# A change to a kernel

A Trainium2 kernel in raw Bass. Each change is traced through the code before it is run; then its result is given, and at the end why.

## The inputs

From the reference program:

~~~python
D_MODEL = 1024
BATCH = 1
SEQ = 256
DEPTH = 2
DEC_BATCH = 8
DEC_SEQ = 4
PAST_LEN = 256
PAGE_SIZE = 128
POOL_WIDTH = D_MODEL // 4
POOL_WINDOWS = (2, 4, 8, 16)
POOL_GROUPS = len(POOL_WINDOWS)
POOL_GROUP_WIDTH = POOL_WIDTH // POOL_GROUPS
POOL_BUF = max(POOL_WINDOWS) - 1
CONV_WIDTH = D_MODEL // 4
CONV_K = 31
CONV_BUF = CONV_K - 1
ATT_HEADS = 4
ATT_HEAD_DIM = D_MODEL // 8
ATT_WIDTH = ATT_HEADS * ATT_HEAD_DIM
ROT_DIM = ATT_HEAD_DIM // 4
ROPE_THETA = 500000.0
MOBA_BLOCK = 256
MOBA_TOPK = 3
MOBA_QUERY_ROWS = 128
MIX_WIDTH = POOL_WIDTH + CONV_WIDTH + ATT_WIDTH
IN_WIDTH = POOL_WIDTH + 2 * CONV_WIDTH + 3 * ATT_WIDTH
N_MEM = 256
MEM_HEADS = 4
MEM_HEAD_DIM = D_MODEL // MEM_HEADS
D_FF = ((8 * D_MODEL // 3 + 127) // 128) * 128
EPS = 1e-6
kernel_name = 'hybrid_pool_conv_moba_decoder_step'
~~~

The reference program's inputs, by name, type and shape:

~~~text
x_prompt: float32 [1, 256, 1024]
x_sample: float32 [8, 4, 1024]
cache_att_k: float32 [2, 20, 128, 4, 128]
cache_att_v: float32 [2, 20, 128, 4, 128]
cache_mem_k: float32 [2, 8, 256, 4, 256]
cache_mem_v: float32 [2, 8, 256, 4, 256]
state_pool: float32 [2, 8, 15, 256]
state_conv: float32 [2, 8, 30, 256]
page_table: int32 [8, 2]
mem_prompt: float32 [1, 256, 1024]
ln_ffn1: float32 [2, 1024]
w_ffn1_in: float32 [2, 1024, 5632]
w_ffn1_out: float32 [2, 2816, 1024]
ln_mix: float32 [2, 1024]
w_in: float32 [2, 1024, 2304]
pool_w: float32 [2, 4, 64, 64]
pool_scale: float32 [2, 256]
conv_dw_w: float32 [2, 31, 256]
conv_dw_b: float32 [2, 256]
conv_ln_g: float32 [2, 256]
conv_ln_b: float32 [2, 256]
conv_pw_w: float32 [2, 256, 256]
conv_pw_b: float32 [2, 256]
att_q_norm: float32 [2, 128]
att_k_norm: float32 [2, 128]
w_out: float32 [2, 1024, 1024]
ln_cross: float32 [2, 1024]
ln_mem: float32 [2, 1024]
w_cq: float32 [2, 1024, 1024]
w_ckv: float32 [2, 1024, 2048]
cq_norm: float32 [2, 256]
ck_norm: float32 [2, 256]
w_co: float32 [2, 1024, 1024]
ln_ffn2: float32 [2, 1024]
w_ffn2_in: float32 [2, 1024, 5632]
w_ffn2_out: float32 [2, 2816, 1024]
~~~

## The kernel

This version passes the check below. Parts that the changes do not touch are left out, as marked.

~~~python
from contextlib import ExitStack
import numpy as np
import concourse.bass as bass
from concourse import mybir
F32 = mybir.dt.float32
F32R = mybir.dt.float32r
I32 = mybir.dt.int32
ACT = mybir.ActivationFunctionType
ALU = mybir.AluOpType
AX = mybir.AxisListType
P = 128
D_MODEL, SEQ, DEPTH, SAMPLES, NEW, PAST, PAGE = 1024, 256, 2, 8, 4, 256, 128
TS = SAMPLES * NEW
T = SEQ + TS
KD = D_MODEL // P
D_FF = ((8 * D_MODEL // 3 + 127) // 128) * 128
KF = D_FF // P
POOL_W, CONV_W, HEADS, DH = 256, 256, 4, 128
ATT_W = HEADS * DH
WINDOWS = (2, 4, 8, 16)
PBUF, CONV_K = max(WINDOWS) - 1, 31
CBUF = CONV_K - 1
N_MEM, MDH = 256, 256
PAGES = PAST // PAGE
ROPE_DIM, THETA = DH // 4, 500000.0
EPS = 1e-6
MASKED = -1e30
PX = PBUF + SEQ + SAMPLES * (PBUF + NEW)
CX = CBUF + SEQ + SAMPLES * (CBUF + NEW)
ROWS = SAMPLES * HEADS * NEW
COLS = {}
# ... lines 32 to 35 left out
N_CONST = _at
PROWS = {}
# ... lines 38 to 43 left out
N_PROWS = _at
PARAMS_BY_POOL = ("conv_dw_w", "conv_dw_b", "conv_ln_g", "conv_ln_b", "conv_pw_b")
PARAMS_BY_ACT = tuple(_n for _n in PROWS if _n not in PARAMS_BY_POOL)
CX_ORDER = []
# ... lines 48 to 50 left out
MIX_ORDER = (["state_in"] + ["win"] * 6 + ["qk_stat", "win"] + ["qk_root"] * 4 + ["win"] + ["rope"] * 2 + ["att_k"] + ["rope"] * 2 + ["att_s", "att_k", "att_s"]
             + ["att_k"] * 2 + ["win"] + ["att_k"] * 2 + ["att_pt"] * 2 + ["att_k"] * 2 + ["tok"] * 3 + ["pool", "state_out"]
             + ["att_o"] * 2 + ["pw", "att_so"])
WIN_COLUMNS = (1, 2, 3, 4, 5, 6, 0, 7, 8)
UNITS, TURNS = {}, {}
# ... lines 56 to 65 left out
N_UNITS = _u
RING_UNITS = N_UNITS + N_UNITS % 2
N_TURNS = _t
assert N_TURNS % 2 == 0
ROPE_ORDER = (0, 2, 1, 3)
FIRST = 0
UNIT = 2048
OUT_PARTS = (8, 8, KF - 16)
def shape_constants():
    c = np.zeros((P, N_CONST), np.float32)
    def put(name, a):
        c[:a.shape[0], COLS[name][0]:COLS[name][0] + a.shape[1]] = a
# ... lines 78 to 86 left out
    inv, first = np.zeros((P, 2), np.float32), np.zeros((P, 2, max(WINDOWS)), np.float32)
    for g, win in enumerate(WINDOWS):
        rows = slice(64 * (g % 2), 64 * (g % 2) + 64)
# ... lines 90 to 101 left out
def trunk_kernel(nc, a, o):
    with ExitStack() as ctx:
        cursor = [nc.sbuf_base + (-nc.sbuf_base) % 64]
        def at(name, shape, dt, offset):
            return nc.alloc_sbuf_tensor_at(name, [P, *shape], dt, offset=offset)
        def region(n_elems):
            start = cursor[0]
            cursor[0] += 4 * n_elems
            cursor[0] += (-cursor[0]) % 32
            return start
        def sb(name, shape, dt=F32):
            return at(name, shape, dt, region(int(np.prod(shape))))
# ... lines 114 to 166 left out
        win_a = at("win_a", [PX], F32, kt_at + 8192)
        win_b = at("win_b", [PX], F32, kt_at + 8192 + 1696)
        win_c = at("win_c", [PX], F32, kt_at + 8192 + 2 * 1696)
# ... lines 170 to 177 left out
        def az(name, shape):
            start = zpos[0]
            zpos[0] += (4 * int(np.prod(shape)) + 31) // 32 * 32
            assert zpos[0] <= arena + 8 * KF * T, name
            return at(name, shape, F32, start)
# ... lines 183 to 187 left out
        pxt = az("pool_ext", [2, PX])
# ... lines 189 to 201 left out
        G = ctx.enter_context(nc.psum_tensor("pairs", [P, 2, 2, 512], F32))
        M = ctx.enter_context(nc.psum_tensor("fixed", [P, 4, 512], F32))
        SCORES, STAT, OUTS, NEWS = 0, 1, 2, 3
        def sem(name):
            return ctx.enter_context(nc.semaphore(name))
# ... lines 207 to 222 left out
        pooled, fresh_ready = sem("pooled"), sem("fresh_ready")
        kv_landed = [sem(f"kv_landed{i}") for i in range(4)]
        conv_new_done = sem("conv_new_done")
# ... lines 226 to 229 left out
        r_ready, pool_in, y_rounded = sem("r_ready"), sem("pool_in"), sem("y_rounded")
# ... lines 231 to 242 left out
        sp_passed, pool_passed, pe_passed = sem("sp_passed"), sem("pool_passed"), sem("pe_passed")
        x_sample_rows = mem_kt[0:TS, 1, 0:4, :].rearrange("p k c -> p (k c)")
        def cc(name, parts=P):
            return const[0:parts, COLS[name][0]:COLS[name][1]]
        ident = cc("ident")
        def par(L, name, k=0):
            r = PROWS[name][0] + k
            return prm_all[:, L, r:r + 1]
        def ap(t, offset, dims, parts=P, part0=0):
            full = t[part0:part0 + parts]
            return bass.AP(tensor=full.tensor, offset=full.offset + offset, ap=[[full.ap[0][0], parts], *dims])
        def into_row(h):
            at_h = COLS["pick"][0] + KD - 1 - h
            return const[:, at_h:at_h + KD]
        def from_row(h):
            return ap(const, COLS["ident"][0] + h, [[0, P]], KD)
        def conv_new(c):
            return cxt[:, c, CBUF + SEQ:].rearrange("p (b r) -> p b r", b=SAMPLES)
        sm = lambda i, n=1: small[:, i:i + n]
        eps = sm(0)
        def pool_diff(c):
            return pool_d[:, c, :]
        def diagonal(c):
            return ap(diag, c * SAMPLES * HEADS * TS, [[HEADS * TS + NEW, SAMPLES], [TS, HEADS], [1, NEW]])
        def spread_q(dve, att):
            for d in range(1 if att else 2):
                src = ap(z, (0 if att else d * T) + SEQ, [[NEW, SAMPLES], [T if att else 2 * T, HEADS], [1, NEW]])
                last = dve.tensor_copy(diagonal(d), src)
            last.then_inc(q_diag_ready, 1)
        def spread_p(dve):
            for c in range(2):
                ins = dve.tensor_copy(diagonal(c), M[:, SCORES, c * P:(c + 1) * P].rearrange("p (h b t) -> p b h t", h=HEADS, b=SAMPLES))
            return ins
        def head_rows(h):
            return slice(TS * h, TS * h + TS)
        def normalise_probs(dve, L, exp_sem, exp_value, tile, parts, done):
            dve.wait_ge(exp_sem, exp_value)
            dve.reciprocal(sm(48, 8), sm(24, 8))
            dve.drain()
            for h in range(HEADS):
                for c, s in enumerate(parts):
                    dve.tensor_scalar(tile[:, h, s], tile[:, h, s], sm(48 + 2 * h + c), None, ALU.mult).then_inc(done, 1)
        def raw_value(L, i, u):
            per_layer = RING_UNITS // 2 - (u % 2) * (RING_UNITS - N_UNITS)
            return 32 * (L * per_layer + i + u // 2 + 1)
        def half_value(L, i, u, half):
            return L * (2 * RING_UNITS) + i * 4 + (2 * u + half + 1)
        def half_inc(u, half):
            return 1 + (2 * (RING_UNITS - N_UNITS) if (u == N_UNITS - 1 and half) else 0)
        def turn_value(L, i, t):
            return L * N_TURNS + i * 2 + (t + 1)
        def passed(L, i, t):
            return turn_value(L, i, t) + 2
# ... lines 296 to 308 left out
        def chunks_of(u):
            for f in ("f1out", "f2out"):
                if UNITS[f] <= u < UNITS[f] + 12:
                    return OUT_PARTS[(u - UNITS[f]) % 3]
            return 8
        def kv_slot(n):
            return n % 2 + (2 if n >= SAMPLES and n % 4 >= 2 else 0)
        def by_act(mem, n):
            return not mem and (2 <= n < SAMPLES + 2 or n in (SAMPLES + 4, SAMPLES + 5))
        def kv_sem(mem, n):
            return act_landed[n % 2] if by_act(mem, n) else kv_landed[kv_slot(n)]
        def kv_value(L, mem, n):
            sizes = [(m, i, PAGES - (PAGES - 1) * m) for m in (False, True) for i in range(2 * SAMPLES) if kv_sem(m, i) is kv_sem(mem, n)]
            done = sum(size for m, i, size in sizes if (m, i) <= (mem, n))
            return L * (16 * sum(size for *_, size in sizes)) + 16 * done
        def page_numbers(eng, n):
            return [eng.value_load(pages[0:1, i:i + 1], min_val=0, max_val=a["cache_att_k"].shape[1] - 1)
                    for i in range((n % SAMPLES) * PAGES, (n % SAMPLES + 1) * PAGES)]
        def load_pages(eng, L, n, numbers):
            cache = a["cache_att_k"] if n < SAMPLES else a["cache_att_v"]
            tile = (att_v2 if kv_slot(n) >= 2 else att_kv)[:, n % 2]
            for c, which in enumerate(numbers):
                eng.dma_start(tile[:, c, :], cache[L, bass.ds(which, 1), :, :, :].rearrange("o p h d -> p (o h d)")
                              ).then_inc(kv_sem(False, n), 16)
        def load_params(eng, names, landed):
            for name in names:
                r, n = PROWS[name]
                src = a[name]
                if name == "conv_dw_w":
                    src = src.rearrange("l j (c p) -> (j c) l p", p=P)
                else:
                    src = src.rearrange("l (c p) -> c l p", p=P)
                eng.dma_start(param_rows[r:r + n, :, :], src).then_inc(landed, 16)
        block = ctx.enter_context(nc.Block())
        @block.sync
        def _(sp):
# ... lines 345 to 347 left out
            def load(L, i, u, src, nk=8, gates=False):
                sp.wait_ge(lo_ready, half_value(L, i, u, 1))
                sp.sem_inc(sp_passed, 1)
                dst = raw[:, u % 2, 0:nk * 256]
                if gates:
                    dst = dst.rearrange("p (k g c) -> p k g c", g=2, c=P)
                    for g in range(2):
                        sp.dma_start(dst[:, :, g, :], src[:, :, g, :]).then_inc(raw_landed[u % 2], 16)
                else:
                    sp.dma_start(dst.rearrange("p (k c) -> p k c", c=256), src).then_inc(raw_landed[u % 2], 32)
            def ffn_in(L, name, w):
                v = w.rearrange("l (k p) (g m c) -> l m p k g c", p=P, g=2, c=P)
                for j in range(2):
                    load(L, FIRST, UNITS[name] + j, v[L, j], gates=True)
                if L == 0 and name == "f1in":
                    sp.dma_start(const[:, P:], a["shape_constants"][:, P:]).then_inc(const_landed, 16)
                    sp.dma_start(rows_in[:, 1, :, :], a["mem_prompt"].rearrange("o (c p) d -> p (o c) d", p=P)).then_inc(mem_landed, 16)
                    sp.dma_start(pages[:, :], a["page_table"].rearrange("(o b) c -> o (b c)", o=1)).then_inc(pages_landed, 16)
                with sp.Fori(1, KF // 2) as i:
                    for j in range(2):
                        load(L, i, UNITS[name] + j, v[L, i * 2 + j], gates=True)
            def ffn_out(L, name, w):
                v = w.rearrange("l (k p) (m c) -> l m p k c", p=P, c=256)
                for m in range(4):
                    for n, nk in enumerate(OUT_PARTS):
                        load(L, 0, UNITS[name] + 3 * m + n, v[L, m, :, 8 * n:8 * n + nk, :], nk)
            def square(L, name, w, order):
                v = w.rearrange("l (k p) (m c) -> l m p k c", p=P, c=256)
                for n, m in enumerate(order):
                    load(L, 0, UNITS[name] + n, v[L, m])
# ... lines 378 to 387 left out
            for m in range(4):
                s = slice(2 * m * P, 2 * (m + 1) * P)
                sp.wait_ge(rows_ready, m + 1)
                sp.dma_start(o["y_prompt"].rearrange("o (c p) d -> p (o c) d", p=P)[:, :, s], y_rows[:, 0:2, s]).then_inc(final_landed, 16)
                sp.wait_ge(sample_rows_ready, m + 1)
                sp.dma_start(o["y_sample"].rearrange("b t d -> (b t) d")[:, s], y_rows[0:TS, 2, s]).then_inc(final_landed, 16)
            sp.wait_ge(final_landed, 128)
        @block.gpsimd
        def _(pool):
            pool.memset(ones[:, :], 1.0).then_inc(fills_done, 1)
            pool.memset(eps, EPS).then_inc(fills_done, 1)
            pool.memset(diag[:, :, :, :], 0.0).then_inc(fills_done, 1)
            pool.memset(pool_w[:, :, :], 0.0).then_inc(fills_done, 1)
            load_params(pool, PARAMS_BY_POOL, rows_landed)
            pool.dma_start(o["s_pool"][:, :, 0:PBUF - NEW, :], a["state_pool"][:, :, NEW:PBUF, :]).then_inc(carry_landed, 16)
            pool.dma_start(o["s_conv"][:, :, 0:CBUF - NEW, :], a["state_conv"][:, :, NEW:CBUF, :]).then_inc(carry_landed, 16)
            pool.wait_ge(pages_landed, 16)
            pool.wait_ge(fills_done, 4)
            pool.wait_ge(start_taken, 6)
            pool.wait_ge(const_landed, 16)
            def pooling(c):
                def add(out, a, b):
                    return pool.tensor_tensor(out, a, b, ALU.add)
                e = pxt[:, c, :]
                low, high = slice(0, 64), slice(64, P)
                inv = cc("inv_win")[:, c:c + 1]
                first = cc("inv_first").rearrange("p (c t) -> p c t", c=2)[:, c, :]
                w, w0 = slice(PBUF, PX), slice(PBUF, PBUF + max(WINDOWS))
                add(win_a[:, 1:], e[:, 1:], e[:, :-1])
                pool.drain()
                if c == 0:
                    sums = win_a, win_b
                    add(win_b[high, 3:], win_a[high, 3:], win_a[high, 1:-2])
                else:
                    sums = win_c, win_a
                    add(win_b[:, 3:], win_a[:, 3:], win_a[:, 1:-2])
                    pool.drain()
                    add(win_c[:, 7:], win_b[:, 7:], win_b[:, 3:-4])
                    pool.drain()
                    add(win_a[high, 15:], win_c[high, 15:], win_c[high, 7:-8])
                pool.drain()
                for g, s in zip(sums, (low, high)):
                    pool.tensor_scalar(pool_diff(c)[s, w], g[s, w], inv[s, :], None, ALU.mult)
                pool.drain()
                for g, s in zip(sums, (low, high)):
                    pool.tensor_tensor(pool_diff(c)[s, w0], g[s, w0], first[s, :], ALU.mult)
                pool.drain()
                ins = pool.tensor_tensor(pool_diff(c)[:, w], pool_diff(c)[:, w], e[:, w], ALU.subtract)
                pool.drain()
                return ins
            for L in range(DEPTH):
                pool.wait_ge(mixer_idle, L + 1)
                for g in range(4):
                    s = slice(64 * (g % 2), 64 * (g % 2) + 64)
                    pool.dma_start(pool_w[s, g // 2, s], a["pool_w"][L, g]).then_inc(mixer_params, 16)
                pool.dma_start(pw_w[:, :, :], a["conv_pw_w"][L].rearrange("(k p) c -> p k c", p=P)).then_inc(mixer_params, 16)
                pool.dma_start(ck_gain[:, :], a["ck_norm"][L].partition_broadcast(P)).then_inc(mixer_params, 16)
                pool.dma_start(pool_rows[0:120, :], a["state_pool"][L].rearrange("b r c -> (b r) c")).then_inc(states_in, 16)
                pool.dma_start(conv_rows[0:120, :, :], a["state_conv"][L].rearrange("(n b) r c -> (b r) n c", n=2)).then_inc(states_in, 16)
                for n in range(2):
                    load_pages(pool, L, n, page_numbers(pool, n))
                pool.wait_ge(pool_in, L + 1)
                pool.sem_inc(pool_passed, 1)
                for c in range(2):
                    pooling(c)
                pool.sem_inc(pooled, 1)
                for c in range(2):
                    windows = ap(cxt, c * CX + CBUF + SEQ, [[CBUF + NEW, SAMPLES], [1, NEW], [1, CONV_K]])
                    taps = ap(prm_all, L * N_PROWS + PROWS["conv_dw_w"][0] + c, [[0, SAMPLES], [0, NEW], [2, CONV_K]])
                    products = ap(tap_products, 0, [[NEW * CONV_K, SAMPLES], [CONV_K, NEW], [1, CONV_K]])
                    pool.tensor_tensor(products, windows, taps, ALU.mult)
                    pool.drain()
                    left = CONV_K
                    while left > 1:
                        half = (left + 1) // 2
                        first = ap(tap_products, 0, [[CONV_K, TS], [1, left - half]])
                        pool.tensor_tensor(first, first, ap(tap_products, half, [[CONV_K, TS], [1, left - half]]), ALU.add)
                        pool.drain()
                        left = half
                    pool.tensor_scalar(conv_acc[:, c, SEQ:T], ap(tap_products, 0, [[CONV_K, TS]]), par(L, "conv_dw_b", c), None, ALU.add)
                    pool.drain()
                pool.sem_inc(conv_new_done, 1)
                for b in (2, 3, 6, 7):
                    numbers = page_numbers(pool, b)
                    if b < 4:
                        pool.wait_ge(score_done, L * (2 * SAMPLES) + SAMPLES)
                    else:
                        pool.wait_ge(v_used, L * (2 * SAMPLES) + b - 4 + 1)
                    pool.sem_inc(pool_passed, 1)
                    load_pages(pool, L, SAMPLES + b, numbers)
                pool.wait_ge(acc_free, passed(L, 0, TURNS["state_out"][0]))
                for name, tile in (("att_k", k_tok), ("att_v", v_tok)):
                    pool.dma_start(o["p_" + name][L].rearrange("o (c p) h d -> p (o c) (h d)", p=P), tile[:, 0:2, :]).then_inc(out_landed, 16)
                    pool.dma_start(o["s_" + name][L].rearrange("b t h d -> (b t) (h d)"), tile[0:TS, 2, :]).then_inc(out_landed, 16)
                pool.dma_start(o["s_pool"][L][:, PBUF - NEW:PBUF, :], sstate[0:TS, 0:POOL_W]).then_inc(out_landed, 16)
                pool.dma_start(o["s_conv"][L][:, CBUF - NEW:CBUF, :], sstate[0:TS, POOL_W:]).then_inc(out_landed, 16)
                pool.dma_start(o["p_pool"][L, 0], pstate[0:PBUF, 0, :]).then_inc(out_landed, 16)
                pool.dma_start(o["p_conv"][L, 0], pstate[0:CBUF, 1, :]).then_inc(out_landed, 16)
                pool.wait_ge(out_landed, L * 160 + 128)
                pool.sem_inc(tiles_free, 1)
                pool.wait_ge(conv_silu, L + 1)
                for n in range(2 * SAMPLES):
# ... lines 490 to 496 left out
                    else:
                        pool.wait_ge(v_used, L * (2 * SAMPLES) + SAMPLES + b - 4 + 1)
                    pool.sem_inc(pool_passed, 1)
                    cache = a["cache_mem_k"] if b < 0 else a["cache_mem_v"]
                    tile = (mem_v2 if kv_slot(n) >= 2 else mem_kv)[:, n % 2]
# ... lines 502 to 506 left out
                pool.wait_ge(out_landed, L * 160 + 160)
                pool.sem_inc(tiles_free, 1)
            pool.wait_ge(carry_landed, 32)
        @block.scalar
        def _(act):
            def copy(out, in_):
                return act.activation(out, in_, ACT.Copy)
            def split(L, i, u, base=0):
                n = chunks_of(u) * 128
                act.wait_ge(raw_landed[u % 2], raw_value(L, i, u))
                kind, n_before = release(u)
                if kind == "turn":
                    act.wait_ge(acc_ready, passed(L, i, n_before))
                else:
                    act.wait_ge(unit_used, L * 16 + n_before + 1)
                for half in range(2):
                    s = slice(half * n, half * n + n)
                    copy(w_hi[:, u % 2, s], raw[:, u % 2, s]).then_inc(hi_ready, half_inc(u, half))
            NORMS = ("ln_ffn1", "ln_mix", "ln_cross", "ln_ffn2")
            def norm_in(L, n, m):
                if n == 0 and L == 0:
                    act.wait_ge(start_taken, 6)
                elif n == 0:
                    act.wait_ge(acc_free, passed(L - 1, 0, TURNS["f2out"][m]))
                else:
                    act.wait_ge(acc_free, passed(L, 0, TURNS[("", "f1out", "wout", "co")[n]][m]))
                for k in (2 * m, 2 * m + 1):
                    act.activation(h_hi[:, k, :], x[:, k, :], ACT.Copy, scale=par(L, NORMS[n], k)).then_inc(x_rounded, 1)
                act.activation(x_squares[:, 2 * m:2 * m + 2, :], x[:, 2 * m:2 * m + 2, :], ACT.Square).then_inc(sq_ready, 1)
            def norm_root(L, n):
                act.wait_ge(stat_ready, L * 4 + n + 1)
                act.activation(norm_r[:, :], M[:, STAT, 0:T], ACT.Sqrt, bias=eps, scale=1.0 / D_MODEL).then_inc(root_ready, 1)
            def ffn(L, first, fin, fout):
                u0 = UNITS[fin]
                def pair_in(i):
                    for j in range(2):
                        split(L, i, u0 + j + 1)
                        if i is FIRST and j == 0:
                            norm_root(L, 3 * first)
                        act.wait_ge(gate_scaled, L * (2 * KF) + i * 2 + (first * KF + j + 1))
                        act.activation(gate_up[:, 0, :], gate_up[:, 0, :], ACT.Silu).then_inc(silu_ready, 1)
                pair_in(FIRST)
# ... lines 549 to 564 left out
            def memory_squares():
                act.wait_ge(mem_landed, 16)
                for c in range(2):
                    act.activation(mem_squares[:, c, :], rows_in[:, 1, c, :], ACT.Square, accum_out=sm(1 + c))
                act.drain()
                act.activation(sm(3, 2), sm(1, 2), ACT.Sqrt, bias=eps, scale=1.0 / D_MODEL).then_inc(mem_sq, 1)
# ... lines 571 to 578 left out
                def key_half(L, t, n, out):
                    act.wait_ge(acc_ready, passed(L, 0, t))
                    copy(out, G[:, t % 2, 0, :]).then_inc(kt_half, 1)
# ... lines 582 to 595 left out
                def prompt_exp(h):
                    act.wait_ge(p_bias, L * 2 + 1)
                    for c, s in ((0, slice(0, 128)), (1, slice(128, 384))):
                        act.activation(probs[:, h, s], probs[:, h, s], ACT.Exp, bias=sm(16 + 2 * h + c), scale=DH ** -0.5,
                                       accum_out=sm(24 + 2 * h + c)).then_inc(p_exp, 1)
# ... lines 601 to 713 left out
        def _(dve):
            def tt(out, in0, in1, op):
                return dve.tensor_tensor(out, in0, in1, op)
            def stt(out, in0, scalar, in1, op0, op1):
                return dve.scalar_tensor_tensor(out, in0, scalar, in1, op0, op1)
            def split(L, i, u):
                n = chunks_of(u) * 128
                for half in range(2):
                    s = slice(half * n, half * n + n)
                    dve.wait_ge(hi_ready, half_value(L, i, u, half))
                    tt(w_lo[:, u % 2, s], raw[:, u % 2, s], w_hi[:, u % 2, s].bitcast(F32), ALU.subtract
                       ).then_inc(lo_ready, half_inc(u, half))
            def hi_lo(items, done, first_step=None):
                n = len(items)
                for k in range(n + 2):
# ... lines 729 to 738 left out
            NORMS = ("ln_ffn1", "ln_mix", "ln_cross", "ln_ffn2")
            def norm_in(L, n, m):
                for k in (2 * m, 2 * m + 1):
                    dve.wait_ge(x_rounded, L * 32 + 8 * n + k + 1)
                    stt(h_lo[:, k, :], x[:, k, :], par(L, NORMS[n], k), h_hi[:, k, :].bitcast(F32), ALU.mult, ALU.subtract).then_inc(h_ready, 1)
                if m > 0:
                    dve.wait_ge(sq_ready, L * 16 + 4 * n + m + 1)
                    ins = tt(x_squares[:, 0:2, :], x_squares[:, 0:2, :], x_squares[:, 2 * m:2 * m + 2, :], ALU.add)
                    if m == 3:
                        ins.then_inc(sq_summed, 1)
                    else:
                        dve.drain()
            def norm_root(L, n):
                dve.wait_ge(root_ready, L * 4 + n + 1)
                dve.reciprocal(norm_r[:, :], norm_r[:, :])
                dve.drain()
            def scaled(out, in_):
                return tt(out, in_, ap(norm_r, 0, [[0, 2], [1, T]]), ALU.mult)
            def free(ins):
                return ins.then_inc(acc_free, 1)
            def acc(L, t, i=0):
                dve.wait_ge(acc_ready, passed(L, i, t))
                return G[:, t % 2, :, :]
            def residual(L, t, m, scale):
                pair = acc(L, t)
                free(stt(x[:, 2 * m:2 * m + 2, :], pair[:, :, 0:T], scale, x[:, 2 * m:2 * m + 2, :], ALU.mult, ALU.add))
            def ffn(L, which, fin, fout):
                u0, t0 = UNITS[fin], TURNS[fin][0]
                def pair_in(i):
                    for j in range(2):
# ... lines 769 to 781 left out
                        dve.drain()
                        tt(lo, gate_up[:, 1, :], hi.bitcast(F32), ALU.subtract).then_inc(g_ready, 1)
                pair_in(FIRST)
                with dve.Fori(1, KF // 2) as i:
# ... lines 786 to 807 left out
            def memory_scaled():
                dve.wait_ge(mem_sq, 1)
                dve.reciprocal(sm(3, 2), sm(3, 2))
                dve.drain()
                for c in range(2):
                    dve.tensor_scalar(rows_in[:, 1, c, :], rows_in[:, 1, c, :], sm(3 + c), None, ALU.mult).then_inc(mem_norm, 1)
            def memory_taken():
                for n in range(4):
                    dve.wait_ge(mem_turned, n + 1)
                    dve.tensor_copy(mem_t[:, 2 * n:2 * n + 2, :], M[:, n, :].rearrange("p (k t) -> p k t", k=2)).then_inc(mem_taken, 1)
            def final_rows(m):
                dve.wait_ge(final_turned, m + 1)
                dve.tensor_copy(y_rows[:, 0:2, 2 * m * P:2 * (m + 1) * P], M[:, 2 * (m % 2), :].rearrange("p (c d) -> p c d", c=2)
                                ).then_inc(rows_ready, 1)
            dve.sem_inc(acc_free, 2)
            dve.sem_inc(lo_ready, 4)
            dve.sem_inc(mixer_idle, 1)
            for n in range(6):
                dve.wait_ge(start_turned, n + 1)
# ... lines 827 to 835 left out
            for L in range(DEPTH):
# ... lines 837 to 841 left out
                dve.wait_ge(const_landed, 16)
                dve.memset(pxt[:, :, 0:PBUF], 0.0)
                dve.memset(cxt[:, :, 0:CBUF], 0.0)
                def pool_new(c):
                    return pxt[:, c, PBUF + SEQ:].rearrange("p (b r) -> p b r", b=SAMPLES)
                pair = acc(L, TURNS["state_in"][0])
                for c in range(2):
                    for half in range(2):
                        dve.tensor_copy(conv_new(c)[:, 4 * half:4 * half + 4, 0:CBUF],
                                        pair[:, 0, 240 * c + 120 * half:240 * c + 120 * half + 120].rearrange("p (b r) -> p b r", b=4))
                    last = dve.tensor_copy(pool_new(c)[:, :, 0:PBUF], pair[:, 1, 120 * c:120 * c + 120].rearrange("p (b r) -> p b r", b=SAMPLES))
                free(last)
                def taps(j0, j1):
                    for j in range(j0, j1):
                        w = PROWS["conv_dw_w"][0] + 2 * j
                        for c in range(2):
                            out, src = conv_acc[:, c, 0:SEQ], cxt[:, c, j:j + SEQ]
                            if j == 0:
                                dve.tensor_scalar(out, src, prm_all[:, L, w + c:w + c + 1], par(L, "conv_dw_b", c), ALU.mult, ALU.add)
                            else:
                                stt(out, src, prm_all[:, L, w + c:w + c + 1], out, ALU.mult, ALU.add)
                        dve.drain()
                def win(n, j0=0, j1=0):
                    split(L, 0, UNITS["win"] + n + 1)
                    if n == 0:
                        norm_root(L, 1)
                    dve.drain()
                    taps(j0, j1)
                    if n == 8:
                        dve.wait_ge(acc_free, passed(L, 0, TURNS["win"][n] - 1))
                    return acc(L, TURNS["win"][n])
                free(scaled(conv_a[:, :, :], win(0)[:, :, 0:T]))
                free(scaled(conv_gate[:, :, :], win(1)[:, :, 0:T]))
                dve.drain()
                dve.sem_inc(gate_in, 1)
                free(scaled(z[:, 0:2, :], win(2)[:, :, 0:T]))
                dve.wait_ge(gate_ready, L + 1)
                tt(cxt[:, :, CBUF:CBUF + SEQ], conv_a[:, :, 0:SEQ], conv_gate[:, :, 0:SEQ], ALU.mult)
                tt(fresh[:, 2:4, :], conv_a[:, :, SEQ:T], conv_gate[:, :, SEQ:T], ALU.mult)
                dve.drain()
                for c in range(2):
                    last = dve.tensor_copy(conv_new(c)[:, :, CBUF:], fresh[:, 2 + c, :].rearrange("p (b t) -> p b t", b=SAMPLES))
                last.then_inc(fresh_ready, 1)
                for n in range(3, 6):
                    free(scaled(z[:, 2 * n - 4:2 * n - 2, :], win(n, 3 * n - 9, 3 * n - 6)[:, :, 0:T]))
                taps(9, 12)
                dve.wait_ge(rq_ready, L * 2 + 1)
                acc(L, TURNS["qk_stat"][0])
                dve.reciprocal(qk_rms[0:KD, :], qk_rms[0:KD, :]).then_inc(r_ready, 1)
                free(dve.drain())
                pair = win(6)
                tt(pxt[:, :, PBUF:PBUF + SEQ], pair[:, :, 0:SEQ], ap(norm_r, 0, [[0, 2], [1, SEQ]]), ALU.mult)
                free(tt(fresh[:, 0:2, :], pair[:, :, SEQ:T], ap(norm_r, SEQ, [[0, 2], [1, TS]]), ALU.mult))
                dve.drain()
                for c in range(2):
                    dve.tensor_copy(pool_new(c)[:, :, PBUF:], fresh[:, c, :].rearrange("p (b t) -> p b t", b=SAMPLES))
                dve.drain()
                dve.sem_inc(pool_in, 1)
                for j in range(4):
                    pair = acc(L, TURNS["qk_root"][j])
                    stt(z[:, 2 * j:2 * j + 2, :], z[:, 2 * j:2 * j + 2, :], par(L, "att_q_norm" if j < 2 else "att_k_norm"), pair[:, :, 0:T],
                        ALU.mult, ALU.mult).then_inc(z_normed, 1)
                    free(dve.drain())
                    if j < 3:
                        taps(12 + j, 13 + j)
                free(scaled(v_t[:, 0:2, :], win(7, 15, 19)[:, :, 0:T]))
                for place, j in enumerate(ROPE_ORDER):
                    if place == 2:
                        dve.wait_ge(acc_free, passed(L, 0, TURNS["att_k"][0]))
                        dve.sem_inc(dve_passed, 1)
                    pair = acc(L, TURNS["rope"][place])
                    turned = z[0:ROPE_DIM, 2 * j:2 * j + 2, :]
                    cos2 = ap(const, COLS["cos"][0], [[0, 2], [1, T]], ROPE_DIM)
                    sin2 = ap(const, COLS["sin"][0], [[0, 2], [1, T]], ROPE_DIM)
                    free(tt(rope_tmp[0:ROPE_DIM, :, :], pair[0:ROPE_DIM, :, 0:T], sin2, ALU.mult))
                    tt(turned, turned, cos2, ALU.mult)
                    dve.drain()
                    tt(turned, turned, rope_tmp[0:ROPE_DIM, :, :], ALU.add).then_inc(z_done, 1)
                    dve.drain()
                spread_q(dve, att=True)
                for j in range(2):
                    if j == 1:
                        dve.wait_ge(acc_free, passed(L, 0, TURNS["att_k"][1]))
                        dve.sem_inc(dve_passed, 1)
                    pair = acc(L, TURNS["att_s"][j])
                    blocks = pair.rearrange("p e (n c) -> p e n c", n=2)[:, :, :, 0:P]
                    causal4 = ap(const, COLS["causal"][0], [[0, 2], [0, 2], [1, P]])
                    out = ap(probs, 2 * j * 384, [[384, 2], [256, 2], [1, P]])
                    tt(out, blocks, causal4, ALU.add)
                    free(dve.tensor_copy(probs[:, 2 * j:2 * j + 2, P:2 * P], pair[:, :, P:2 * P]))
                dve.drain()
                peak = small[:, 72:80].rearrange("p (h c) -> p h c", c=2)
                dve.tensor_reduce(peak[:, :, 0], probs[:, :, 0:P], AX.X, ALU.max, negate=True)
                dve.tensor_reduce(peak[:, :, 1], probs[:, :, P:384], AX.X, ALU.max, negate=True)
                dve.drain()
                dve.tensor_scalar(sm(16, 8), sm(72, 8), DH ** -0.5, None, ALU.mult).then_inc(p_bias, 2)
                taps(19, 27)
                free(scaled(v_t[:, 2:4, :], win(8)[:, :, 0:T]))
                normalise_probs(dve, L, p_exp, L * 16 + 8, probs, (slice(0, P), slice(P, 384)), p_probs)
                dve.wait_ge(acc_free, passed(L, 0, TURNS["att_k"][5]))
                dve.sem_inc(dve_passed, 1)
                for j in range(2):
                    pair = acc(L, TURNS["att_pt"][j])
                    free(dve.tensor_copy(probs_t[:, 2 * j:2 * j + 2, :], pair[:, :, 0:384]))
                taps(27, CONV_K)
                dve.sem_inc(conv_done, 1)
                dve.wait_ge(news_done, L + 1)
                dve.wait_ge(score_done, L * (2 * SAMPLES) + SAMPLES)
                dve.tensor_copy(sprobs[:, 0:PAST], M[:, SCORES, 0:PAST])
                tt(sprobs[:, PAST:], M[:, NEWS, 0:TS], cc("own"), ALU.add)
                dve.drain()
                dve.tensor_reduce(sm(64), sprobs[:, :], AX.X, ALU.max, negate=True)
                dve.drain()
                dve.tensor_scalar(sm(5), sm(64), DH ** -0.5, None, ALU.mult).then_inc(s_bias, 1)
                dve.wait_ge(acc_free, passed(L, 0, TURNS["att_k"][SAMPLES - 1]))
                dve.sem_inc(dve_passed, 1)
                for c in range(3):
                    n = P if c < 2 else TS
                    pair = acc(L, TURNS["tok"][c])
                    dve.tensor_copy(k_tok[0:n, c, :], pair[0:n, 0, :])
                    last = dve.tensor_copy(v_tok[0:n, c, :], pair[0:n, 1, :])
                    free(last)
                    if c == 0:
                        dve.wait_ge(s_exp, L * 2 + 1)
                        dve.reciprocal(sm(7), sm(6))
                        dve.drain()
                        dve.tensor_scalar(sprobs[:, :], sprobs[:, :], sm(7), None, ALU.mult).then_inc(s_probs, 1)
                dve.wait_ge(ln_sum, L + 1)
                for c in range(2):
                    last = stt(conv_acc[:, c, :], M[:, STAT, 0:T], -1.0 / CONV_W, conv_acc[:, c, :], ALU.mult, ALU.add)
                last.then_inc(ln_centred, 1)
                dve.wait_ge(s_turned, L * 2 + 1)
# ... lines 974 to 977 left out
                for c in range(2):
                    last = stt(y_lo[:, c, :], pair[:, c, 0:T], par(L, "pool_scale", c), y_hi[:, c, :].bitcast(F32), ALU.mult, ALU.subtract
                               ).then_inc(y_ready, 1)
                free(dve.drain())
                pair = acc(L, TURNS["state_out"][0])
                dve.tensor_copy(sstate[0:TS, :], pair[0:TS, 0, :])
                dve.tensor_copy(pstate[0:PBUF, 0, :], pair[0:PBUF, 1, 0:256])
                free(dve.tensor_copy(pstate[0:CBUF, 1, :], pair[0:CBUF, 1, 256:512]))
                dve.wait_ge(ln_root, L + 1)
                dve.reciprocal(norm_r[:, :], norm_r[:, :])
                dve.drain()
                for c in range(2):
                    last = stt(conv_acc[:, c, :], conv_acc[:, c, :], par(L, "conv_ln_g", c), norm_r[:, :], ALU.mult, ALU.mult)
                last.then_inc(ln_out, 1)
                for j in range(2):
                    pair = acc(L, TURNS["att_o"][j])
                    s = slice(4 + 2 * j, 6 + 2 * j)
                    dve.tensor_copy(y_hi[:, s, 0:SEQ], pair[:, :, 0:SEQ])
                    dve.drain()
                    free(tt(y_lo[:, s, 0:SEQ], pair[:, :, 0:SEQ], y_hi[:, s, 0:SEQ].bitcast(F32), ALU.subtract))
                pair = acc(L, TURNS["pw"][0])
                dve.wait_ge(y_rounded, L * 4 + 4)
# ... lines 1000 to 1008 left out
                dve.drain()
                tt(lo, new, hi.bitcast(F32), ALU.subtract).then_inc(y_ready, 1)
                free(dve.drain())
                for n in range(4):
# ... lines 1013 to 1029 left out
                def ckv_out(n):
                    pair = acc(L, TURNS["ckv"][n])
                    if n < HEADS:
                        dve.wait_ge(mk_sq, L * 8 + 2 * n + 2)
                        free(dve.tensor_copy(mk[:, :, n * MDH:(n + 1) * MDH], pair[:, :, 0:MDH]))
                    else:
                        free(dve.tensor_copy(mv[:, :, (n - HEADS) * MDH:(n - HEADS + 1) * MDH], pair[:, :, 0:MDH]))
# ... lines 1037 to 1066 left out
                for c in range(2):
                    for h in range(HEADS):
                        s = slice(h * MDH, (h + 1) * MDH)
                        stt(mk[:, c, s], mk[:, c, s], sm(56 + 4 * c + h), ck_gain[:, :], ALU.mult, ALU.mult).then_inc(mk_ready, 1)
                ckv_out(4)
                dve.wait_ge(score_done, L * 16 + 2 * SAMPLES)
                dve.tensor_reduce(sm(64), M[:, SCORES, 0:N_MEM], AX.X, ALU.max, negate=True)
                dve.drain()
                dve.tensor_scalar(sm(5), sm(64), MDH ** -0.5, None, ALU.mult).then_inc(s_bias, 1)
                dve.wait_ge(s_exp, L * 2 + 2)
                dve.reciprocal(sm(7), sm(6))
                dve.drain()
                dve.tensor_scalar(cx_sprobs[:, :], cx_sprobs[:, :], sm(7), None, ALU.mult).then_inc(s_probs, 1)
                split(L, 0, UNITS["ckv"] + 6)
                ckv_out(5)
# ... lines 1082 to 1089 left out
                for j in range(2):
# ... lines 1091 to 1093 left out
                    dve.drain()
                    dve.tensor_scalar(sm(16 + 4 * j, 4), sm(72 + 4 * j, 4), MDH ** -0.5, None, ALU.mult).then_inc(cx_bias, 1)
                for j in range(2):
                    dve.wait_ge(p_exp, L * 16 + 8 + 4 * j + 4)
                    free(dve.reciprocal(sm(48 + 4 * j, 4), sm(24 + 4 * j, 4)))
                dve.drain()
                for h in range(HEADS):
                    for c in range(2):
                        s = slice(256 * c, 256 * c + 256)
                        dve.tensor_scalar(cx_probs[:, h, s], cx_probs[:, h, s], sm(48 + 2 * h + c), None, ALU.mult).then_inc(p_probs, 1)
                split(L, 0, UNITS["co"])
                ckv_out(7)
# ... lines 1106 to 1131 left out
        def _(pe):
            def mm(out, lhsT, rhs, start=True, stop=True, **kw):
                return pe.matmul(out, lhsT, rhs, start=start, stop=stop, **kw)
            def take(L, t, i=0):
                pe.wait_ge(acc_free, turn_value(L, i, t))
                return G[:, t % 2, :, :]
            def unit(L, i, u, pair, rhs, first=True, last=True, nk=8, k0=0, tokens=T, wait=None):
                for k in range(nk):
                    if k % (nk // 2) == 0:
                        pe.wait_ge(lo_ready, half_value(L, i, u, k // (nk // 2)) + 4)
                    if wait is not None:
                        wait(k0 + k)
                    r_hi, r_lo = rhs(k0 + k)
# ... lines 1145 to 1151 left out
            def norm(L, n):
                pe.wait_ge(sq_summed, L * 4 + n + 1)
                for k in range(2):
                    ins = mm(M[:, STAT, 0:T], ones[:, :], x_squares[:, k, :], k == 0, k == 1)
                ins.then_inc(stat_ready, 1)
            def h(k):
                return h_hi[:, k, :], h_lo[:, k, :]
            def h_wait(L, n):
                return lambda k: pe.wait_ge(h_ready, L * 32 + 8 * n + k + 1)
            def ffn(L, which, n, fin, fout):
                def pair_in(i):
                    for j in range(2):
                        pair = take(L, TURNS[fin][j], i)
                        unit(L, i, UNITS[fin] + j, pair, h, wait=h_wait(L, n))
                        if i is FIRST and j == 0:
                            norm(L, n)
# ... lines 1168 to 1170 left out
                for m in range(4):
                    pair = take(L, TURNS[fout][m])
                    for q, nk in enumerate(OUT_PARTS):
                        unit(L, 0, UNITS[fout] + 3 * m + q, pair, lambda k: (g_hi[:, k, :], g_lo[:, k, :]),
                                   q == 0, q == 2, nk, 8 * q,
                                   wait=(lambda k: pe.wait_ge(g_ready, L * (2 * KF) + which * KF + k + 1)) if m == 0 else None)
                        if q == 0 and m > 0 and fout == "f2out" and L + 1 == DEPTH:
                            final_turn(L, m - 1)
# ... lines 1179 to 1182 left out
            def turn(out, in_, n=P):
                return pe.transpose(out, in_, ident[0:n, 0:n])
            def memory_turn():
                pe.wait_ge(mem_norm, 2)
                for n in range(4):
                    for e in range(2):
                        for c in range(2):
                            ins = turn(M[:, n, 256 * e + P * c:256 * e + P * c + P], rows_in[:, 1, c, (2 * n + e) * P:(2 * n + e + 1) * P])
                    ins.then_inc(mem_turned, 1)
            def final_turn(L, m):
                pe.wait_ge(acc_free, passed(L, 0, TURNS["f2out"][m]))
                if m > 1:
                    pe.wait_ge(rows_ready, m - 1)
                    pe.wait_ge(sample_rows_ready, m - 1)
                for c in range(3):
                    n = P if c < 2 else TS
                    for e in range(2):
                        at_e = (c % 2) * 2 * P + e * P
                        ins = turn(M[0:n, 2 * (m % 2) + c // 2, at_e:at_e + P], x[:, 2 * m + e, c * P:c * P + n])
                ins.then_inc(final_turned, 1)
# ... lines 1203 to 1224 left out
            for L in range(DEPTH):
# ... lines 1226 to 1234 left out
                def win(n):
                    pair = take(L, TURNS["win"][n])
                    unit(L, 0, UNITS["win"] + n, pair, h, wait=h_wait(L, 1))
                    if n == 0:
                        norm(L, 1)
                def att_scores(b):
                    pe.wait_ge(kt_whole, L * SAMPLES + b + 1)
                    for hd in range(HEADS):
                        ins = mm(M[head_rows(hd), SCORES, 0:PAST], diag[:, 0, b * HEADS + hd, :], att_kt[:, b % 2, hd, :],
                                 b == 0, b == SAMPLES - 1, skip_group_check=True)
                    ins.then_inc(score_done, 1)
                def att_turned(b):
                    pair = take(L, TURNS["att_k"][b])
                    pe.wait_ge(kv_sem(False, b), kv_value(L, False, b))
                    for hd in range(HEADS):
                        for c in range(PAGES):
                            col = 256 * (hd % 2) + P * c
                            ins = turn(pair[:, hd // 2, col:col + P], att_kv[:, b % 2, c, hd * P:(hd + 1) * P])
                    ins.then_inc(acc_ready, 1)
                def att_keys(b):
                    att_scores(b)
                    att_turned(b + 2)
# ... lines 1257 to 1320 left out
                pe.wait_ge(conv_done, L + 1)
                pe.wait_ge(conv_new_done, L + 1)
                for c in range(2):
                    ins = mm(M[:, STAT, 0:T], ones[:, :], conv_acc[:, c, :], c == 0, c == 1)
# ... lines 1325 to 1329 left out
                pair = take(L, TURNS["pool"][0])
                pe.wait_ge(pooled, L + 1)
                pe.wait_ge(mixer_params, L * 96 + 96)
                for c in range(2):
# ... lines 1334 to 1338 left out
                pair = take(L, TURNS["state_out"][0])
                pe.wait_ge(fresh_ready, L + 1)
                for k in range(4):
                    turn(pair[0:TS, 0, k * P:(k + 1) * P], fresh[:, k, :])
# ... lines 1343 to 1355 left out
                def att_values(b):
                    n = SAMPLES + b
                    tile = att_v2 if b % 4 >= 2 else att_kv
                    pe.wait_ge(kv_sem(False, n), kv_value(L, False, n))
                    for c in range(PAGES):
                        for hd in range(HEADS):
                            ins = mm(M[head_rows(hd), OUTS, 0:DH], diag[:, c, b * HEADS + hd, :], tile[:, b % 2, c, hd * DH:(hd + 1) * DH],
                                     False, b == SAMPLES - 1 and c == PAGES - 1, skip_group_check=True)
                    ins.then_inc(v_used, 1)
# ... lines 1365 to 1387 left out
                def y(k):
                    return y_hi[:, k, :], y_lo[:, k, :]
# ... lines 1390 to 1412 left out
                def mem_keys(b):
                    pe.wait_ge(kv_sem(True, b), kv_value(L, True, b))
                    for half in range(2):
                        pair = take(L, TURNS["mem_k"][2 * b + half])
                        for q in range(4):
                            for c in range(2):
                                hd = 4 * half + q
                                col = 256 * (q % 2) + P * c
                                ins = turn(pair[:, q // 2, col:col + P], mem_kv[:, b % 2, c, hd * P:(hd + 1) * P])
                        ins.then_inc(acc_ready, 1)
                def mem_scores(b):
                    pe.wait_ge(acc_free, passed(L, 0, TURNS["mem_k"][2 * b + 1]))
                    for d in range(2):
                        for hd in range(HEADS):
                            ins = mm(M[head_rows(hd), SCORES, 0:N_MEM], diag[:, d, b * HEADS + hd, :], mem_kt[:, b % 2, 2 * hd + d, :],
                                     b == 0 and d == 0, b == SAMPLES - 1 and d == 1, skip_group_check=True)
                    ins.then_inc(score_done, 1)
                def mem_values(b):
                    n = SAMPLES + b
                    tile = mem_v2 if b % 4 >= 2 else mem_kv
                    pe.wait_ge(kv_sem(True, n), kv_value(L, True, n))
                    for c in range(2):
                        for hd in range(HEADS):
                            ins = mm(M[head_rows(hd), OUTS, 0:MDH], diag[:, c, b * HEADS + hd, :], tile[:, b % 2, c, hd * MDH:(hd + 1) * MDH],
                                     b == 0 and c == 0, b == SAMPLES - 1 and c == 1, skip_group_check=True)
                    ins.then_inc(v_used, 1)
# ... lines 1439 to 1527 left out
_OUTS = {
# ... lines 1529 to 1535 left out
def kernel(**inputs):
# ... lines 1537 to 1543 left out
    ins = {key[3:]: nc.dram_tensor(key, a.shape, _mybir.dt.from_np(a.dtype), kind="ExternalInput").ap() for key, a in arrays.items()}
    outs = {name: nc.dram_tensor(f"out_{name}", shape, _mybir.dt.float32, kind="ExternalOutput").ap() for name, shape in _OUTS.items()}
# ... lines 1546 to 1549 left out
~~~

## The check

Each version is built for the chip and then run in the instruction-level simulator with its race detector on. The run must end, and the outputs must be finite and agree with the reference within bounds. A version can fail by a data race, a semaphore race, a deadlock, NaN or inf, wrong values, a read of memory that it has not written, or a refusal by the build. The simulator fills memory that was never written with NaN and refuses most reads of bytes that still belong to an earlier tile. The race detector takes semaphore waits and drains, with what follows from them, as order. Queue order serves between TensorE's matmuls and transposes, except in the row-tile case below; on another engine it does not order a compute instruction's write after an earlier compute instruction's read, whatever the distance. It also counts as data races, when nothing orders them, two engines on one PSUM bank and 32-partition quadrant, reads included; two matmuls from different row tiles of one tiling mode into one bank and quadrant; and two Pool instructions in which different Q7 cores both read or both write the same 16 partitions, the cores being counted from each operand's start partition. A wait on an engine's compute instruction covers its earlier compute instructions. Most reads of SBUF or PSUM bytes last written under another tensor's name are refused, padding included.

## Change 1, to the kernel above

~~~diff
--- before.py
+++ after.py
@@ -405,36 +405,6 @@
             pool.wait_ge(fills_done, 4)
             pool.wait_ge(start_taken, 6)
             pool.wait_ge(const_landed, 16)
-            def pooling(c):
-                def add(out, a, b):
-                    return pool.tensor_tensor(out, a, b, ALU.add)
-                e = pxt[:, c, :]
-                low, high = slice(0, 64), slice(64, P)
-                inv = cc("inv_win")[:, c:c + 1]
-                first = cc("inv_first").rearrange("p (c t) -> p c t", c=2)[:, c, :]
-                w, w0 = slice(PBUF, PX), slice(PBUF, PBUF + max(WINDOWS))
-                add(win_a[:, 1:], e[:, 1:], e[:, :-1])
-                pool.drain()
-                if c == 0:
-                    sums = win_a, win_b
-                    add(win_b[high, 3:], win_a[high, 3:], win_a[high, 1:-2])
-                else:
-                    sums = win_c, win_a
-                    add(win_b[:, 3:], win_a[:, 3:], win_a[:, 1:-2])
-                    pool.drain()
-                    add(win_c[:, 7:], win_b[:, 7:], win_b[:, 3:-4])
-                    pool.drain()
-                    add(win_a[high, 15:], win_c[high, 15:], win_c[high, 7:-8])
-                pool.drain()
-                for g, s in zip(sums, (low, high)):
-                    pool.tensor_scalar(pool_diff(c)[s, w], g[s, w], inv[s, :], None, ALU.mult)
-                pool.drain()
-                for g, s in zip(sums, (low, high)):
-                    pool.tensor_tensor(pool_diff(c)[s, w0], g[s, w0], first[s, :], ALU.mult)
-                pool.drain()
-                ins = pool.tensor_tensor(pool_diff(c)[:, w], pool_diff(c)[:, w], e[:, w], ALU.subtract)
-                pool.drain()
-                return ins
             for L in range(DEPTH):
                 pool.wait_ge(mixer_idle, L + 1)
                 for g in range(4):
@@ -446,11 +416,7 @@
                 pool.dma_start(conv_rows[0:120, :, :], a["state_conv"][L].rearrange("(n b) r c -> (b r) n c", n=2)).then_inc(states_in, 16)
                 for n in range(2):
                     load_pages(pool, L, n, page_numbers(pool, n))
-                pool.wait_ge(pool_in, L + 1)
-                pool.sem_inc(pool_passed, 1)
-                for c in range(2):
-                    pooling(c)
-                pool.sem_inc(pooled, 1)
+                pool.wait_ge(fresh_ready, L + 1)
                 for c in range(2):
                     windows = ap(cxt, c * CX + CBUF + SEQ, [[CBUF + NEW, SAMPLES], [1, NEW], [1, CONV_K]])
                     taps = ap(prm_all, L * N_PROWS + PROWS["conv_dw_w"][0] + c, [[0, SAMPLES], [0, NEW], [2, CONV_K]])
@@ -861,6 +827,32 @@
                             else:
                                 stt(out, src, prm_all[:, L, w + c:w + c + 1], out, ALU.mult, ALU.add)
                         dve.drain()
+                def pooling(c):
+                    e = pxt[:, c, :]
+                    low, high = slice(0, 64), slice(64, P)
+                    inv = cc("inv_win")[:, c:c + 1]
+                    first = cc("inv_first").rearrange("p (c t) -> p c t", c=2)[:, c, :]
+                    w, w0 = slice(PBUF, PX), slice(PBUF, PBUF + max(WINDOWS))
+                    tt(win_a[:, 1:], e[:, 1:], e[:, :-1], ALU.add)
+                    dve.drain()
+                    if c == 0:
+                        sums = win_a, win_b
+                        tt(win_b[high, 3:], win_a[high, 3:], win_a[high, 1:-2], ALU.add)
+                    else:
+                        sums = win_c, win_a
+                        tt(win_b[:, 3:], win_a[:, 3:], win_a[:, 1:-2], ALU.add)
+                        dve.drain()
+                        tt(win_c[:, 7:], win_b[:, 7:], win_b[:, 3:-4], ALU.add)
+                        dve.drain()
+                        tt(win_a[high, 15:], win_c[high, 15:], win_c[high, 7:-8], ALU.add)
+                    dve.drain()
+                    for g, rows in zip(sums, (low, high)):
+                        stt(pool_diff(c)[rows, w], g[rows, w], inv[rows, :], e[rows, w], ALU.mult, ALU.subtract)
+                        tt(g[rows, w0], g[rows, w0], first[rows, :], ALU.mult)
+                    dve.drain()
+                    for g, rows in zip(sums, (low, high)):
+                        ins = tt(pool_diff(c)[rows, w0], g[rows, w0], e[rows, w0], ALU.subtract)
+                    return ins
                 def win(n, j0=0, j1=0):
                     split(L, 0, UNITS["win"] + n + 1)
                     if n == 0:
@@ -896,7 +888,6 @@
                 for c in range(2):
                     dve.tensor_copy(pool_new(c)[:, :, PBUF:], fresh[:, c, :].rearrange("p (b t) -> p b t", b=SAMPLES))
                 dve.drain()
-                dve.sem_inc(pool_in, 1)
                 for j in range(4):
                     pair = acc(L, TURNS["qk_root"][j])
                     stt(z[:, 2 * j:2 * j + 2, :], z[:, 2 * j:2 * j + 2, :], par(L, "att_q_norm" if j < 2 else "att_k_norm"), pair[:, :, 0:T],
@@ -935,15 +926,18 @@
                 dve.tensor_reduce(peak[:, :, 1], probs[:, :, P:384], AX.X, ALU.max, negate=True)
                 dve.drain()
                 dve.tensor_scalar(sm(16, 8), sm(72, 8), DH ** -0.5, None, ALU.mult).then_inc(p_bias, 2)
-                taps(19, 27)
+                taps(19, 23)
                 free(scaled(v_t[:, 2:4, :], win(8)[:, :, 0:T]))
                 normalise_probs(dve, L, p_exp, L * 16 + 8, probs, (slice(0, P), slice(P, 384)), p_probs)
+                dve.wait_ge(conv_new_done, L + 1)
+                pooling(0)
                 dve.wait_ge(acc_free, passed(L, 0, TURNS["att_k"][5]))
                 dve.sem_inc(dve_passed, 1)
                 for j in range(2):
                     pair = acc(L, TURNS["att_pt"][j])
                     free(dve.tensor_copy(probs_t[:, 2 * j:2 * j + 2, :], pair[:, :, 0:384]))
-                taps(27, CONV_K)
+                pooling(1).then_inc(pooled, 1)
+                taps(23, CONV_K)
                 dve.sem_inc(conv_done, 1)
                 dve.wait_ge(news_done, L + 1)
                 dve.wait_ge(score_done, L * (2 * SAMPLES) + SAMPLES)
~~~

### Trace

**Step 1. Inventory of the diff.**
- Hunk 1 deletes Pool's `pooling(c)`, which used `win_a`, `win_b`, `win_c`, `pxt`, `pool_d` and the constants `inv_win` and `inv_first`.
- Hunk 2 replaces Pool's `wait_ge(pool_in, L + 1)`, `sem_inc(pool_passed, 1)`, two `pooling` calls and `sem_inc(pooled, 1)` with `wait_ge(fresh_ready, L + 1)`.
- Hunk 3 adds a `pooling(c)` on VectorE with fused `stt` forms, an in-place multiply of the window sums and fewer drains.
- Hunk 4 deletes VectorE's `sem_inc(pool_in, 1)`.
- Hunk 5 splits the conv taps as 19–23 and 23–31, adds a wait on `conv_new_done`, places `pooling(0)` before the `att_pt` copies and `pooling(1).then_inc(pooled, 1)` after them.

**Step 2. Semaphore counts.** Is `pooled` still raised once a layer? PE waits `pe.wait_ge(pooled, L + 1)`. The single `pooling(1).then_inc(pooled, 1)` gives 1 after L = 0 and 2 after L = 1, which matches. `pool_in` loses its increment and its printed wait together. `pool_passed` loses one increment a layer; no printed line waits on it, and left-out lines cannot be judged. `conv_new_done` keeps one increment a layer and gains a second waiter, which is harmless to a monotone count.

**Step 3. Does Pool's earlier start read finished data?** The tap product reads `cxt` from `CBUF + SEQ` on. VectorE writes the old rows in `conv_new(c)[:, 4 * half:4 * half + 4, 0:CBUF]` and the new ones in `conv_new(c)[:, :, CBUF:]`, whose last copy carries `.then_inc(fresh_ready, 1)`. A wait on that copy covers VectorE's earlier instructions, so both parts have landed at value L + 1. The writer of `prm_all` is in a left-out part; its order is not settled here. `conv_acc[:, c, SEQ:T]` is disjoint from VectorE's `conv_acc[:, c, 0:SEQ]`.

**Step 4. Can the new wait close a cycle?** VectorE waits `conv_new_done` after `normalise_probs`. Pool reaches that increment after `fresh_ready`, which VectorE raised before the z projections, and no other wait stands between on Pool. The page loads for n = 0, 1 precede it and have no wait on later VectorE work. For L = 1 the same chain holds with value 2. No cycle appears in the printed lines.

**Step 5. Operands and arithmetic.** PX = 15 + 256 + 8·19 = 423, so a window tile needs 1692 bytes of its 1696. All operands of the high half start at partition 64 and of the low half at 0, so no quadrants are mixed. `inv[rows, :]` is a `[64, 1]` pointer scalar, a legal place in `scalar_tensor_tensor`. The results also agree: `g*inv - e` over w = 15:423, then 15:31 overwritten with `g*first - e`. The unwritten heads are not read: `win_a` is written from 1 and read from 1, `win_b` from 3, `win_c` from 7. The values are therefore right if the instructions run one after another.

**Step 6. Neighbours inside the fused loop.** The loop is:
`stt(pool_diff(c)[rows, w], g[rows, w], inv[rows, :], e[rows, w], ALU.mult, ALU.subtract)`
`tt(g[rows, w0], g[rows, w0], first[rows, :], ALU.mult)`
For c = 0, first trip, `g` is `win_a`, `rows` is 0:64. The `stt` reads `win_a[0:64, 15:423]`; the next instruction writes `win_a[0:64, 15:31]`. What orders that write after that read? No `dve.drain()` stands between, neither has a semaphore, and VectorE makes no wait there. The drain comes only after both trips of the loop.

The check states that outside TensorE queue order does not put a write after an earlier read, whatever the distance. Does the VectorE flush between operations help? The Trainium skill's VectorE page calls the implicit DRAIN a start-to-start gap rather than a visibility fence; it measures a read after a write there, and the detector counts only waits and explicit drains. So 16 columns on 64 partitions are read and then rewritten unordered. The second trip repeats it with `win_b[64:128]`, and c = 1 with `win_c[0:64]` and `win_a[64:128]`.

The removed Pool form kept `g` unchanged: it wrote only `pool_diff(c)` from the sums and drained between steps, so the hazard arrived with the in-place multiply.

**Step 7. The drain dropped from the end of `pooling`.** The last loop reads `g[rows, w0]`, in `pooling(0)` that is `win_a[0:64, 15:31]`. `pooling(1)` begins with `tt(win_a[:, 1:], ...)`, a write of the same bytes. Between them are a wait on `acc_free`, `sem_inc(dve_passed, 1)` and two `att_pt` copies. Could a wait cover it? `passed(L, 0, TURNS["att_k"][5])` counts frees up to a turn preceding `att_pt`, and the waits for both `att_pt` turns ask PE. PE's `take` of turn t needs `acc_free` = t + 1, that is frees through turn t − 2 given the two initial increments; for `att_pt[1]` that is `att_k[5]`, not the `att_pt[0]` copy that follows `pooling(0)`. No printed line brings completion of `pooling(0)` back to VectorE, so this is a second unordered write after read, also on `win_b[64:128]`.

**Step 8. The rest of the new accesses.** The final writes of `pool_diff(c)[rows, w0]` overlap the `stt` writes of the same bytes, but `dve.drain()` after the first loop orders them. The early additions each have a drain before their consumer. `pool_d` is consumed through `pooled`, on the last instruction of `pooling(1)`, and that wait covers VectorE's earlier work. The windows share the `kt_at` area with other tiles at 8192 and beyond. Taps 19–23 then 23–31 cover 19..30 once each, each followed by a drain, before `conv_done`.

**Step 9. Weighing.** Counts, arithmetic, operand rules and progress hold in the printed lines. The fault met first is step 6: an `stt` read of `win_a` followed at once by an in-place write of its columns 15:31 with no drain. It sits in straight-line code and is reached in layer 0 on every schedule. Step 7 is a further one of the same kind. The forecast is that the race detector reports a data race on the window sums in `pooling(0)`.

Verdict before the run: it fails with a data race (chance of passing: 5 in 100).

### Result

The version failed with a data race.

~~~text
RaceCondition: Single-core race (core 0)
WRITE(win_a_96) without proper synchronization with prior op READ(win_a_96) which is DVE instruction #324, but this WRITE is only synchronized with DVE instructions through #323.
Prior Instruction I-3534 : DVE TensorScalarPtr out=[dt.float32@pool_diff_111_set+15:[[846, 64], [1, 408]]] in=[dt.float32@win_a_96_set+15:[[423, 64], [1, 408]], dt.float32@shape_consts_53_set+303:[[945, 64], [1, 1]], dt.float32@pool_ext_109_set+15:[[846, 64], [1, 408]]] op0=AluOpType.mult reverse0=False op1=AluOpType.subtract reverse1=False apply_transpose=False is_tensor_scalar_addr=False is_scalar_tensor_tensor=True is_tensor_tensor_scan=False negate_second_output=False 
Current Instruction I-3535 : DVE TensorTensor out=[dt.float32@win_a_96_set+15:[[423, 64], [1, 16]]] in=[dt.float32@win_a_96_set+15:[[423, 64], [1, 16]], dt.float32@shape_consts_53_set+305:[[945, 64], [1, 16]]] op=AluOpType.mult 
~~~

## Trying a fix

Step 6 found this: I-3534 is the `stt` reading `win_a[0:64, 15:423]`, DVE #324, and I-3535 the `tt` writing columns 15:31, synchronized only through #323. A drain must part them in each trip. Step 7's read before `pooling(1)` needs one too.

~~~diff
--- before.py
+++ after.py
@@ -849,4 +849,5 @@
                     for g, rows in zip(sums, (low, high)):
                         stt(pool_diff(c)[rows, w], g[rows, w], inv[rows, :], e[rows, w], ALU.mult, ALU.subtract)
+                        dve.drain()
                         tt(g[rows, w0], g[rows, w0], first[rows, :], ALU.mult)
                     dve.drain()
@@ -932,4 +933,5 @@
                 dve.wait_ge(conv_new_done, L + 1)
                 pooling(0)
+                dve.drain()
                 dve.wait_ge(acc_free, passed(L, 0, TURNS["att_k"][5]))
                 dve.sem_inc(dve_passed, 1)
~~~

The new drain puts every in-place multiply after the `stt` that read the same sums, for both values of `c`. The drain after `pooling(0)` orders its last reads before `pooling(1)` rewrites `win_a` and `win_b`. No semaphore count or address changes. The remaining risk is a hidden fault from Pool's earlier start: the placement of `tap_products` and the loading of `prm_all` are in parts left out, so a second race there is possible but not likely. Chance of passing: 80 in 100.

The patched version passed the check.

The run confirms the order of the patched lines in the simulator; the patched version was not run on a chip. It cures the fault. "A drain must part them in each trip" is too strong: one drain between two loops would serve. The drain after `pooling(0)` matters for `win_a` only, as `win_b` had one already, and no run tested it alone.

## Why change 1 failed

The rule comes from the check: outside TensorE, queue order does not put a write after an earlier read. The removed Pool form was protected because, once the sums were formed, it wrote only `pool_diff(c)` from them, and it ended each call with a drain before the sums were formed again.

Whether a chip would be harmed is unclear. The Trainium skill's VectorE page measures stale same-engine reads after writes, which is the opposite order from the write after a read here, and the patched and unpatched versions were not compared on a chip.

The trace in hindsight. The forecast was right, and step 6 decided it. One piece of step 7 is false: "also on `win_b[64:128]`". In `pooling(1)` the write of `win_b` comes after `tt(win_a[:, 1:], ...)` and `dve.drain()`, so that drain orders it; only `win_a` is exposed. That `win_a` pair is likely a real second fault for the checker, not run by itself; the patched version orders it with the drain after `pooling(0)`.

Step 4 also misplaces `fresh_ready`: VectorE raises it after the first z projection, `win(2)`, and before the other three, which does not change that step's conclusion. Step 8's claim on the shared `kt_at` area rested on left-out lines. The passing run raised none of the doubts left open in steps 2 and 3.

To carry over. When a rewritten step on an engine other than TensorE starts updating its source in place, or a helper that reuses scratch tiles is called twice, check for a drain or wait between each earlier read and the next write of those bytes.
